# A change to a kernel

A Trainium2 kernel in raw Bass. Each change is traced through the code before it is run; then its result is given, and at the end why.

## The inputs

From the reference program:

~~~python
D_MODEL = 1024
BATCH = 1
SEQ = 1024
DEPTH = 2
CHUNK = 64
Q_BLOCK = 128
HEAD_DIM = 64
ROT_DIM = HEAD_DIM // 4
ROPE_THETA = 500000.0
EPS = 1e-6
N_FOX_HEADS = 8
N_DSA_HEADS = 8
N_IDX_HEADS = 8
IDX_DIM = 64
TOPK_MAX = 256
FOX_W = N_FOX_HEADS * HEAD_DIM
DSA_W = N_DSA_HEADS * HEAD_DIM
EVEN_SIZES = (FOX_W, FOX_W, FOX_W, N_FOX_HEADS,
              DSA_W, HEAD_DIM, HEAD_DIM,
              N_IDX_HEADS * IDX_DIM, IDX_DIM, N_IDX_HEADS)
EVEN_IN = FOX_W * 3 + N_FOX_HEADS + DSA_W + 2 * HEAD_DIM + N_IDX_HEADS * IDX_DIM + IDX_DIM + N_IDX_HEADS
EVEN_MIX = FOX_W + DSA_W
N_SWA_HEADS = 16
N_SWA_KV = 2
WINDOW = 128
WINDOW_CHUNKS = WINDOW // CHUNK
ODD_SIZES = (N_SWA_HEADS * HEAD_DIM, N_SWA_KV * HEAD_DIM, N_SWA_KV * HEAD_DIM)
ODD_IN = N_SWA_HEADS * HEAD_DIM + 2 * N_SWA_KV * HEAD_DIM
ODD_MIX = N_SWA_HEADS * HEAD_DIM
D_FF = 2816
CONV_W = 3
N_EVEN = (DEPTH + 1) // 2
N_ODD = DEPTH // 2
kernel_name = 'hybrid_fox_dsa_swa_convffn'
F32 = jnp.float32
def setup_inputs(seed: int = 0) -> dict:
    key = jax.random.key(seed)
    ks = jax.random.split(key, 16)
    n = jax.random.normal
    x = n(ks[0], (BATCH, SEQ, D_MODEL), F32)
    positions = (jax.random.randint(ks[1], (BATCH, 1), 0, 4096)
                 + jnp.arange(SEQ)[None, :]).astype(jnp.int32)
    norm_gains = 1.0 + 0.05 * n(ks[2], (DEPTH, 4, D_MODEL), F32)
    even_w_in = n(ks[3], (N_EVEN, D_MODEL, EVEN_IN), F32) * D_MODEL ** -0.5
    even_b_forget = 3.0 + 0.5 * n(ks[4], (N_EVEN, N_FOX_HEADS), F32)
    even_w_out = n(ks[5], (N_EVEN, EVEN_MIX, D_MODEL), F32) * EVEN_MIX ** -0.5
    odd_w_qkv = n(ks[6], (N_ODD, D_MODEL, ODD_IN), F32) * D_MODEL ** -0.5
    odd_sinks = 0.5 * n(ks[7], (N_ODD, N_SWA_HEADS), F32)
    odd_w_out = n(ks[8], (N_ODD, ODD_MIX, D_MODEL), F32) * ODD_MIX ** -0.5
    ffn_w_in = n(ks[9], (DEPTH, D_MODEL, 2 * D_FF), F32) * D_MODEL ** -0.5
    ffn_conv_w = n(ks[10], (DEPTH, CONV_W, 2 * D_FF), F32) * CONV_W ** -0.5
    ffn_conv_b = 0.01 * n(ks[11], (DEPTH, 2 * D_FF), F32)
    ffn_w_out = n(ks[12], (DEPTH, D_FF, D_MODEL), F32) * D_FF ** -0.5
    return {'x': x, 'positions': positions, 'norm_gains': norm_gains,
            'even_w_in': even_w_in, 'even_b_forget': even_b_forget, 'even_w_out': even_w_out,
            'odd_w_qkv': odd_w_qkv, 'odd_sinks': odd_sinks, 'odd_w_out': odd_w_out,
            'ffn_w_in': ffn_w_in, 'ffn_conv_w': ffn_conv_w, 'ffn_conv_b': ffn_conv_b,
            'ffn_w_out': ffn_w_out}
def setup_inputs(seed=0):
    import zlib
    import numpy as np
    out = dict(_drawn_inputs(seed))
    spreads = {}
    factors = {'odd_sinks': 8.0, 'ffn_conv_b': 4.343}
    for name, (base, spread) in spreads.items():
        noise = np.random.default_rng([zlib.crc32(name.encode()), seed]).standard_normal(out[name].shape)
        drawn = base * np.exp(spread * noise) if base else spread * noise
        out[name] = __import__('jax').numpy.asarray(drawn.astype(out[name].dtype))
    for name, factor in factors.items():
        out[name] = (out[name] * factor).astype(out[name].dtype)
    return out
~~~

## The kernel

This version passes the check below. Parts that the changes do not touch are left out, as marked.

~~~python
from contextlib import ExitStack
from itertools import accumulate
import numpy as np
import concourse.bass as bass
from concourse import mybir
F32 = mybir.dt.float32
F32R = mybir.dt.float32r
BF16 = mybir.dt.bfloat16
I32 = mybir.dt.int32
U32 = mybir.dt.uint32
ALU = mybir.AluOpType
ACT = mybir.ActivationFunctionType
AX = mybir.AxisListType
P = 128
T = 1024
# ... lines 16 to 19 left out
HD = 64
# ... lines 21 to 33 left out
K_ID, K_TRI, K_SWA, K_DSA1, K_CHUNK = 0, 128, 256, 512, 640
K_FREQ, K_EPS, K_ONE, K_NROW, K_BIT, K_END = 768, 769, 770, 771, 780, 812
# ... lines 36 to 68 left out
    def sem(self, name):
        Stage.used.append(self.nc.alloc_semaphore(f"{self.name}_{name}"))
        return Stage.used[-1]
# ... lines 72 to 90 left out
def pack_hi(act, q_pack, x, r):
    own, _ = halves(r)
    return act.activation(q_pack[own, :], x[own, :], ACT.Copy)
def pack_lo(dve, q_pack, x, r):
    own, other = halves(r)
    return dve.tensor_tensor(q_pack[other, :], x[own, :], q_pack[own, :].bitcast(F32), ALU.subtract)
def packed_scores(pe, out, q, k_hi, k_lo):
    pe.matmul(out, q, k_hi, start=True, stop=False)
    return pe.matmul(out, q, k_lo, start=False, stop=True)
# ... lines 100 to 113 left out
class FrontWeights:
    N_KEY, N_MISC, N_IQ, N_FQK, N_DQ, N_FV = 0, 1, 2, 6, 14, 18
    N_ALL = N_FV + 4
    FV_AT = (2, 3, 0, 1)
    EARLY = 2
    def __init__(self, st, w):
# ... lines 120 to 123 left out
        self.hi_done, self.lo_done, self.prod_done = st.sem("hi_done"), st.sem("lo_done"), st.sem("prod_done")
# ... lines 125 to 136 left out
    def load(self, sp, n):
        if n >= 2:
            sp.wait_ge(self.lo_done, n - 1)
        for c, width, to in self.pieces(n):
            sp.dma_start(self.raw[n % 2][:, :, to:to + width], self.w[:, :, c:c + width]).then_inc(self.w_in[n % 2], 16)
    def hi(self, sc, n):
        sc.wait_ge(self.w_in[n % 2], 16 * sum(len(self.pieces(m)) for m in range(n % 2, n + 1, 2)))
        if n >= 4:
            sc.wait_ge(self.prod_done, n - 3)
        sc.activation(self.w_hi[:, n % 4], self.raw[n % 2][:], ACT.Copy).then_inc(self.hi_done, 1)
    def lo(self, pool, n):
# ... lines 148 to 150 left out
        lo.then_inc(self.lo_done, 1)
# ... lines 152 to 157 left out
    def first_lo(self, pe, n, act):
        out = self.prod[n][:, 0:HALF]
        pe.wait_ge(self.lo_done, n + 1)
# ... lines 161 to 165 left out
def setup_stage(nc, block, g, x, positions, norm_gains, conv_w, conv_b, b_forget, consts, gain, act, fw):
    with Stage(nc, "setup") as st:
# ... lines 168 to 183 left out
        turned, hi_done, lo_done = st.sem("turned"), st.sem("hi_done"), st.sem("lo_done")
# ... lines 185 to 188 left out
        def _(sp):
            xv = x[0].rearrange("(b p) d -> p b d", p=P)
            for b in range(TB):
                sp.dma_start(xin[:, b, :], xv[:, b, :]).then_inc(x_in[b], 16)
                if b == 0:
                    sp.dma_start(g.const[:], consts).then_inc(const_in, 16)
# ... lines 195 to 213 left out
        def _(sc):
# ... lines 215 to 221 left out
            def hi(b):
                sc.wait_ge(turned, b + 1)
# ... lines 224 to 252 left out
        def _(pe):
            pe.wait_ge(const_in, 16)
            ident = g.const[:, K_ID:K_ID + P]
            def turn(b):
                pe.wait_ge(h_ready, b + 1)
                if b >= 3:
                    pe.wait_ge(lo_done, (1, 2, 4, 5, 6)[b - 3])
                for k in range(KT):
                    mm = pe.transpose(room(b)[:, k, :], h[:, b % 4, k * P:(k + 1) * P], ident)
                mm.then_inc(turned, 1)
# ... lines 263 to 267 left out
            for what, i in SETUP_PE:
# ... lines 269 to 272 left out
                elif what == "hi":
                    if i == 0:
                        pe.wait_ge(lo_done, TB // 2)
# ... lines 276 to 279 left out
        def _(dve):
# ... lines 281 to 306 left out
            def lo(b):
                dve.wait_ge(hi_done, b + 1)
                dve.tensor_tensor(act.block(act.lo, b), room(b)[:], act.block(act.hi, b).bitcast(F32),
                                  ALU.subtract).then_inc(lo_done, 1)
            def norm(b):
# ... lines 312 to 314 left out
                if b >= 4:
                    dve.wait_ge(turned, b - 3)
# ... lines 317 to 343 left out
def even_front_stage(nc, block, g, fw, act, fqk, dq, fv, kk, dv, iw, isc, packs, select, rounds, pre, heads):
    N_KEY, N_MISC, N_IQ, N_FQK, N_DQ, N_FV = fw.N_KEY, fw.N_MISC, fw.N_IQ, fw.N_FQK, fw.N_DQ, fw.N_FV
    ROPED = [N_KEY] + [N_IQ + i for i in range(4)] + [N_DQ + i for i in range(4)]
# ... lines 347 to 356 left out
    qp, k_hi, k_lo = packs
    def dest(n):
        if n == N_KEY:
            return kk[:]
        if n == N_MISC:
            return misc
        return dq[:, n - N_DQ, :] if n >= N_DQ else fqk[:, n - N_FQK, :] if n >= N_FQK else iq[:, n - N_IQ, :]
# ... lines 364 to 366 left out
    with Stage(nc, "front") as st:
        w_hi, w_lo, prod = fw.w_hi, fw.w_lo, fw.prod
        aux = [st.ps(f"aux{s}", [P, T]) for s in range(2)]
        hi_done, lo_done, prod_done, taken = fw.hi_done, fw.lo_done, fw.prod_done, st.sem("taken")
        swapped = [st.sem(f"swapped{i}") for i in range(2)]
        cleared, cos_done, sin_done, rope_done = (st.sem(x) for x in ("cleared", "cos_done", "sin_done", "rope_done"))
        misc_turned, misc_taken = st.sem("misc_turned"), st.sem("misc_taken")
        key_hi, key_lo, q_hi, q_lo = st.sem("key_hi"), st.sem("key_lo"), st.sem("q_hi"), st.sem("q_lo")
        dots_done, rel_done, summed = st.sem("dots_done"), st.sem("rel_done"), st.sem("summed")
        forget_step, forget_exp, stored = st.sem("forget_step"), st.sem("forget_exp"), st.sem("stored")
        ones_set, fv_done, fv_taken = st.sem("ones_set"), st.sem("fv_done"), st.sem("fv_taken")
# ... lines 378 to 398 left out
        def _(sp):
            def swap(n):
                r = ROPED.index(n)
                sp.wait_ge(taken, n + 1)
                if r == 0:
                    sp.wait_ge(cleared, 1)
                elif n < N_DQ:
                    sp.wait_ge(rope_done, r)
                else:
                    sp.wait_ge(cleared, 2)
# ... lines 409 to 425 left out
        def _(sc):
            def hi(n):
                fw.hi(sc, n)
            def take(n):
                sc.wait_ge(prod_done, n + 1)
# ... lines 431 to 440 left out
                sc.activation(dest(n), prod[n % 2][:], ACT.Copy).then_inc(taken, 1)
            def pack_head(i, r):
# ... lines 443 to 445 left out
                pack_hi(sc, qp[(2 * i + r) % 4], iq[:, i, :], r).then_inc(q_hi, 1)
# ... lines 447 to 458 left out
            for r in range(2):
                sc.activation(k_hi[HD * r:HD * r + HD, :], kk[0:HD, :], ACT.Copy).then_inc(key_hi, 1)
# ... lines 461 to 466 left out
            sc.activation(forget, forget, ACT.Ln, bias=g.const[0:NH, K_ONE:K_ONE + 1]).then_inc(forget_exp, 1)
# ... lines 468 to 479 left out
            def pre_pack(b):
                h = b if b < 2 else (b - 3) // 2
                if b == 0:
                    sc.wait_ge(lo_done, fw.N_ALL)
                if b < 2:
                    pack_hi(sc, pre.q[h], heads[h][0], h % 2).then_inc(pre_hi, 1)
                elif b == 2:
                    sc.activation(pre.mask_id[:], ident, ACT.Copy).then_inc(pre_hi, 1)
                    sc.activation(pre.mask[:], g.const[:, K_TRI:K_TRI + P], ACT.Copy).then_inc(pre_hi, 1)
                elif b <= 6:
                    own, other = halves(h % 2)
                    if b < 6:
                        sc.activation(pre.k_hi[h][own if b % 2 else other, :], heads[h][2][own, :], ACT.Copy).then_inc(pre_hi, 1)
# ... lines 493 to 502 left out
            for b in range(TB):
                sc.wait_ge(ones_set, b + 2)
# ... lines 505 to 514 left out
        def _(pool):
            pool.wait_ge(fw.act_ready, TB)
            pool.memset(rot_in_fqk, 0.0).then_inc(cleared, 1)
            pool.memset(dv[:, :, HD:VW], 1.0).then_inc(ones_set, 1)
            for n in [*range(2, BY_DVE[0]), *range(BY_DVE[-1] + 1, fw.N_ALL)]:
                if n == BY_DVE[-1] + 1:
                    pool.wait_ge(lo_done, n)
                fw.lo(pool, n)
                if n == N_DQ:
                    pool.wait_ge(dots_done, len(steps))
                    pool.memset(rot_in_fv, 0.0).then_inc(cleared, 1)
            def set_ones(b):
                pool.wait_ge(rope_done, ROPED.index(N_DQ) + 1 + min(3, (NH * VW * (b + 1) - 1) // T))
                pool.memset(fv[:, b, :, HD:VW], 1.0).then_inc(ones_set, 1)
# ... lines 529 to 532 left out
            def pre_keys(h, i, r):
                own = halves(h % 2)[0]
# ... lines 535 to 539 left out
            pool.wait_ge(ones_set, 2)
# ... lines 541 to 544 left out
            pool.wait_ge(ones_set, 4)
# ... lines 546 to 549 left out
            pool.wait_ge(ones_set, 6)
# ... lines 551 to 555 left out
            pool.wait_ge(ones_set, TB + 1)
            own = halves(1)[0]
# ... lines 558 to 563 left out
        def _(pe):
# ... lines 565 to 570 left out
            def dots(n):
                h, b = steps[n]
                if n % NB == 0:
                    pe.wait_ge(q_lo, h + 1)
# ... lines 575 to 579 left out
            def project(n, scores=None):
# ... lines 581 to 591 left out
                pe.wait_ge(lo_done, n + 1)
                for k in range(KT):
                    mm = lo_weight_pass(pe, outs, w_lo[:, n % 4, k, :], [x[:, k, :] for x in x_hi], k == KT - 1)
                    if k == KT - 1:
                        mm.then_inc(prod_done, 1)
# ... lines 597 to 603 left out
            pe.wait_ge(key_lo, 2)
# ... lines 605 to 622 left out
            pe.wait_ge(lo_done, N_FV + 2)
# ... lines 624 to 628 left out
            pe.wait_ge(lo_done, N_FV + 4)
# ... lines 630 to 637 left out
        def _(dve):
# ... lines 639 to 641 left out
            def rope_part(n, part):
                r, dst, turned = ROPED.index(n) + 1, dest(n), turned_buffer(n)
# ... lines 644 to 646 left out
                elif part == 1:
                    dve.tensor_tensor(turned, turned, g.sin[:], ALU.mult).then_inc(sin_done, 1)
                else:
                    dve.wait_ge(cos_done, r)
                    dve.wait_ge(sin_done, r)
                    dve.tensor_tensor(dst, dst, turned, ALU.add).then_inc(rope_done, 1)
            def pack_head(i, r):
                dve.wait_ge(q_hi, 2 * i + r + 1)
                pack_lo(dve, qp[(2 * i + r) % 4], iq[:, i, :], r).then_inc(q_lo, 1)
# ... lines 656 to 688 left out
            for r in range(2):
                dve.wait_ge(key_hi, r + 1)
                dve.tensor_tensor(k_lo[HD * r:HD * r + HD, :], kk[0:HD, :], k_hi[0:HD, :].bitcast(F32), ALU.subtract).then_inc(key_lo, 1)
# ... lines 692 to 698 left out
            def weight_lo(n):
                dve.wait_ge(hi_done, n + 1)
                dve.wait_ge(lo_done, n)
                dve.tensor_tensor(w_lo[:, n % 4], fw.raw[n % 2][:], w_hi[:, n % 4].bitcast(F32), ALU.subtract).then_inc(lo_done, 1)
# ... lines 703 to 725 left out
    pre.hi_done, pre.lo_done, pre.bias_in, pre.fv_done, pre.fv_taken = pre_hi, pre_lo, pre_bias, fv_done, fv_taken
# ... lines 727 to 729 left out
KB = 1024
class OddFront:
    N_KEY, N_Q, N_V, N_ALL = 0, 1, 9, 10
    ROPED = list(range(9))
    COLUMN = [C_OK] + [C_OQ + P * i for i in range(8)] + [C_OV]
    PAIRS, ROWS = 4, 8
    NG = 4 * TB
# ... lines 737 to 741 left out
    EARLY = 2
    def __init__(self, nc, g, st, base, act, new_act, w, sinks, early, w_mix, mix_rows, x_src, x_mid, gains, ps, stats, x_in, x_out, gain_in,
                 sq1, iv1, sq2, iv2, mixed, summed, h_ready):
# ... lines 745 to 748 left out
        self.sq1, self.iv1, self.sq2, self.iv2 = sq1, iv1, sq2, iv2
        self.mixed, self.summed, self.h_ready = mixed, summed, h_ready
        def at(nm, shape, dt, offset):
            return nc.alloc_sbuf_tensor_at(f"odd_{nm}", shape, dt, offset=offset)
        K = base
# ... lines 754 to 756 left out
        W = K + 64 * KB
        self.raw = [at(f"raw{i}", [P, KT, P], F32, W + 4 * KB * (2 + i)) for i in range(2)]
        ring = [at(f"w_hi{i}", [P, KT, P], F32R, W + 16 * KB * i) for i in range(2)]
        self.w_hi = early[0] + [ring[n % 2] for n in range(self.EARLY, self.N_ALL)]
        ring = [at(f"w_lo{i}", [P, KT, P], F32R, W + 16 * KB * i + 4 * KB) for i in range(2)]
        self.w_lo = early[1] + [ring[n % 2] for n in range(self.EARLY, self.N_ALL)]
        self.pT = [at(f"probT{i}", [P, self.PAIRS, P], F32, W + 2 * KB * (2 + i)) for i in range(2)]
        self.o = at("o", [P, 2, 2 * self.PAIRS, HD], F32, W + 8 * KB)
        self.o_hi = at("o_hi", [P, KT, P], F32R, W + 12 * KB)
        self.o_lo = at("o_lo", [P, KT, P], F32R, W + 16 * KB)
        self.h = at("h", [P, D], F32, W + 20 * KB)
        self.junk = at("junk", [P, D], BF16, W + 24 * KB)
        k_at = K + 90 * KB + 512
        self.k_hi = [at(f"k_hi{i}", [P, T], F32R, k_at + 4 * KB * i) for i in range(2)]
        self.k_lo = [at(f"k_lo{i}", [P, T], F32R, k_at + 4 * KB * (2 + i)) for i in range(2)]
        v_at = k_at + 16 * KB
        self.v_even = at("v_even", [P, TB, 2, VW], F32, v_at)
        self.v_odd = at("v_odd", [P, TB - 1, 2, VW], F32, v_at + 4 * TB * 2 * VW)
        fm_at = k_at + 24 * KB
# ... lines 776 to 782 stand in the diff
        self.mx, self.arg, self.es, self.den, self.inv = (
            at(x, [P] + rows, F32, small + 96 + 128 * i) for i, x in enumerate(("mx", "arg", "es", "den", "inv")))
        self.shift, self.nsink8 = at("shift", [P] + rows, F32R, small + 736), at("nsink8", [P, 8], F32, small + 864)
        self.ss, self.var, self.rstd = stats
        self.tmp, self.half = ([at(f"{x}{i}", [P, TB], F32, K + 90 * KB + 384 + 64 * j + 32 * i) for i in range(2)] for j, x in enumerate(("tmp", "half")))
        self.link, self.links = st.sem("link"), 0
        self.x, self.t = g.sin, g.cos
        self.qp = at("q", [P, 2, 2, KT, 4, 2, CHUNK], F32R, new_act.offset)
        self.prod, self.aux = [ps[0], ps[1]], [ps[2], ps[3]]
        self.S, self.ST = ([ps[i][:, HALF * h:HALF * h + HALF] for h in range(2)] for i in (0, 1))
        self.O, self.U, self.Y = ps[2][:, 0:HALF], ps[2][:, HALF:T], ps[3]
        self.w_in, self.sink_in = [st.sem(f"w_in{s}") for s in range(2)], st.sem("sink_in")
        self.hi_done, self.lo_done, self.prod_done, self.taken = st.sem("whi"), st.sem("wlo"), st.sem("prod_done"), st.sem("taken")
        self.swapped = [st.sem(f"swapped{i}") for i in range(2)]
        self.cleared, self.cos_done, self.sin_done, self.rope_done = (st.sem(x) for x in ("cleared", "cos_done", "sin_done", "rope_done"))
        self.v_turned, self.v_taken, self.ones_set, self.sink_ready = (st.sem(x) for x in ("v_turned", "v_taken", "ones_set", "sink_ready"))
# ... lines 799 to 805 stand in the diff
        self.o_turned, self.o_hi_done, self.o_lo_done = st.sem("o_turned"), st.sem("o_hi_done"), st.sem("o_lo_done")
        self.root1, self.root2 = st.sem("root1"), st.sem("root2")
        self.y_done, self.y_taken = st.sem("y_done"), st.sem("y_taken")
        self.h_turned, self.h_hi_done, self.h_lo_done = st.sem("h_turned"), st.sem("h_hi_done"), st.sem("h_lo_done")
        self.uses = []
        for n in range(4 * TB + 14):
            if n % 4 == 3 and n // 4 < TB:
# ... lines 813 to 821 left out
    def dest(self, n):
        return self.fm[n % 3]
# ... lines 824 to 827 left out
    def values_of(self, c, kv):
        if c == 0:
            return self.v_even[0:CHUNK, 0, kv, :]
        return self.v_even[:, c // 2, kv, :] if c % 2 else self.v_odd[:, c // 2 - 1, kv, :]
    def queries_of(self, i, c):
        return self.qp[:, c // 8, c % 2, i, c // 2 % 4].rearrange("p s q -> p (s q)")
    def group_queries(self, n):
        kv, c = self.where(n)
        return self.qp[:, c // 8, c % 2, self.PAIRS * kv:self.PAIRS * kv + self.PAIRS, c // 2 % 4]
    def pack_views(self, n, h, r):
        x = self.dest(n)[:, HALF * h:HALF * h + HALF].rearrange("p (b t q) -> p t b q", t=2, q=CHUNK)
# ... lines 839 to 849 left out
    def sync(self, sp, load_up):
        wv = self.w.rearrange("(k p) c -> p k c", p=P)
        def swap(r):
            n = self.ROPED[r]
            sp.wait_ge(self.taken, n + 1)
            if r == 0:
                sp.wait_ge(self.cleared, 2)
# ... lines 857 to 859 left out
            swap_halves(sp, self.swap[r % 2], self.dest(n), self.swapped[r % 2])
        for n in range(self.EARLY, self.N_ALL):
            if n >= self.EARLY + 2:
                swap(n - self.EARLY - 2)
                sp.wait_ge(self.lo_done, n - 1 - self.EARLY)
            sp.dma_start(self.raw[n % 2][:], wv[:, :, self.COLUMN[n]:self.COLUMN[n] + P]).then_inc(self.w_in[n % 2], 16)
            if n == self.EARLY + 1:
                sp.dma_start(self.sink[:].rearrange("p i s -> p (i s)"), self.sinks.partition_broadcast(P)).then_inc(self.sink_in, 16)
        for r in range(self.N_ALL - self.EARLY - 2, len(self.ROPED)):
            swap(r)
        sp.wait_ge(self.prod_done, self.N_ALL)
        for k in range(KT):
            for i, r in enumerate(self.mix_rows(k)):
                sp.dma_start(self.mraw[k][HD * i:HD * i + HD, :], self.w_mix[r:r + HD, :]).then_inc(self.m_in[k], 16)
        sp.wait_ge(self.q_lo, 32)
        sp.wait_ge(self.v_turned, 2)
# ... lines 876 to 891 stand in the diff
                sp.wait_ge(self.x_out[(b - 1) % 2], 16 * ((b - 1) // 2 + 1))
                sp.wait_ge(self.h_ready, b)
            sp.dma_start(self.x[:], rows[b]).then_inc(self.x_in[b % 2], 16)
            if b == TB - 2:
                load_up(0)
                load_up(1)
    def scalar(self, sc, split_w):
        N_KEY, N_V, N_Q, N_ALL, NG = self.N_KEY, self.N_V, self.N_Q, self.N_ALL, self.NG
        def hi(n):
            sc.wait_ge(self.w_in[n % 2], 16 * ((n - self.EARLY) // 2 + 1))
            sc.wait_ge(self.prod_done, n - 1)
            sc.activation(self.w_hi[n][:], self.raw[n % 2][:], ACT.Copy).then_inc(self.hi_done, 1)
# ... lines 904 to 910 stand in the diff
        def pack_keys():
            sc.wait_ge(self.rope_done, 1)
            for kv in range(2):
                for r in range(2):
                    sc.activation(self.k_hi[kv][HD * r:HD * r + HD, :], self.dest(N_KEY)[HD * kv:HD * kv + HD, :], ACT.Copy).then_inc(self.key_hi, 1)
        def pack_queries(n):
            sc.wait_ge(self.rope_done, self.ROPED.index(n) + 1)
            for h in range(2):
                for r in range(2):
                    q, x = self.pack_views(n, h, r)
                    pack_hi(sc, q, x, r).then_inc(self.q_hi, 1)
        def exp(n):
            nk = self.keys_of(self.where(n)[1])
            sc.wait_ge(self.ST_ready, n + 1)
            if n >= 2:
                sc.wait_ge(self.O_ready, n - 1)
            sc.activation(self.pT[n % 2][0:nk].rearrange("p a b -> p (a b)"), self.ST[n % 2][0:nk, :], ACT.Exp, scale=0.125).then_inc(self.exp_done, 1)
        def sink_exp(n):
            sc.wait_ge(self.arg_ready, n + 1)
            if n >= self.ROWS:
                sc.wait_ge(self.den_ready, n - self.ROWS + 1)
            sc.activation(self.es[:, n % self.ROWS, :], self.arg[:, n % self.ROWS, :], ACT.Exp).then_inc(self.es_done, 1)
# ... lines 933 to 970 left out
        for n in range(N_Q, N_V):
            take(n)
            if n + 2 < N_ALL:
# ... lines 974 to 976 left out
        pack_queries(N_V - 1)
        take(N_V)
        for n in range(self.LAST_SLOT):
            if n < NG:
# ... lines 981 to 997 left out
        part_hi("h", 2 * TB - 4)
        second(TB - 1)
        part_hi("h", 2 * TB - 3)
        split_w(2)
        part_hi("h", 2 * TB - 2)
        part_hi("h", 2 * TB - 1)
# ... lines 1004 to 1050 stand in the diff
            if 0 <= b < self.BY_POOL and i < 2:
                root(b, i)
    def rsqrt(self, pool, i, b, ready):
        v, y, t, half = (x[i][:, b:b + 1] for x in (self.var, self.rstd, self.tmp, self.half))
        def link(ins):
            self.links += 1
            ins.then_inc(self.link, 1)
# ... lines 1058 to 1067 left out
    def tensor(self, pe):
        N_KEY, N_V, N_Q, N_ALL, NG = self.N_KEY, self.N_V, self.N_Q, self.N_ALL, self.NG
        act, ident = self.act, self.g.const[:, K_ID:K_ID + P]
        H = [slice(h * HALF, (h + 1) * HALF) for h in range(2)]
        def turn_values(i):
            pe.wait_ge(self.taken, N_V + 1)
            for b in range(TB - i):
                mm = pe.transpose(self.aux[i][:, b * P:(b + 1) * P], self.dest(N_V)[:, b * P + CHUNK * i:(b + 1) * P + CHUNK * i], ident)
            mm.then_inc(self.v_turned, 1)
        def project(n):
            left = slice(1, 2)
            if n >= self.EARLY:
                pe.wait_ge(self.hi_done, n + 1 - self.EARLY)
# ... lines 1081 to 1083 left out
            for k in range(KT):
                hi_weight_passes(pe, outs, self.w_hi[n][:, k, :], [x[:, k, :] for x in x_hi], [x[:, k, :] for x in x_lo], k == 0)
                if k == 1 and n == N_V:
                    scores(0)
                if k == 4 and n == N_V:
                    scores(1)
            if n >= self.EARLY:
                pe.wait_ge(self.lo_done, n + 1 - self.EARLY)
            for k in range(KT):
                mm = lo_weight_pass(pe, outs, self.w_lo[n][:, k, :], [x[:, k, :] for x in x_hi], k == KT - 1)
            mm.then_inc(self.prod_done, 1)
        def scores(n):
            kv, c = self.where(n)
            if n == 0:
                pe.wait_ge(self.taken, N_ALL - 1)
                pe.wait_ge(self.key_hi, 4)
                pe.wait_ge(self.q_lo, 16)
            if n == 2:
                pe.wait_ge(self.q_lo, 32)
            if n >= 2:
                pe.wait_ge(self.mx_ready, n - 1)
            for u in range(self.PAIRS):
                out = self.S[n % 2][:, u * P:u * P + self.keys_of(c)]
                mm = pe.matmul(out, self.queries_of(self.PAIRS * kv + u, c), self.k_hi[kv][:, self.window(c)], start=True, stop=True)
            mm.then_inc(self.S_ready, 1)
        def turned_scores(n):
            kv, c = self.where(n)
# ... lines 1111 to 1131 stand in the diff
            for u in range(self.PAIRS):
                mm = pe.matmul(self.O[:, u * VW:(u + 1) * VW], self.pT[n % 2][0:nk, u, :], self.values_of(c, kv), start=True, stop=True)
            mm.then_inc(self.O_ready, 1)
        def mix(b, k):
            pe.wait_ge(self.m_lo[k % 2], k // 2 + 1)
            pe.wait_ge(self.o_lo_done, 2 * b + 1 + k // 4)
            if b and k == 0:
# ... lines 1139 to 1142 left out
        for n in range(N_ALL):
# ... lines 1144 to 1147 left out
        for n in range(self.LAST_SLOT + 1):
            if n + 3 < NG:
                scores(n + 3)
            if n < NG:
# ... lines 1152 to 1155 left out
            if 1 <= n <= NG:
# ... lines 1157 to 1161 left out
    def turn_parts(self, pe, n):
        ident = self.g.const[:, K_ID:K_ID + P]
# ... lines 1164 to 1183 left out
    def vector(self, dve, up_lo):
        N_KEY, N_V, N_Q, N_ALL, NG, g = self.N_KEY, self.N_V, self.N_Q, self.N_ALL, self.NG, self.g
        def rope(n):
            i = self.ROPED.index(n)
            r, dst, turned = i + 1, self.dest(n)[:], self.swap[i % 2][:]
            dve.wait_ge(self.swapped[i % 2], 64 * (i // 2 + 1))
            dve.tensor_tensor(dst, dst, g.cos[:], ALU.mult).then_inc(self.cos_done, 1)
            dve.tensor_tensor(turned, turned, g.sin[:], ALU.mult).then_inc(self.sin_done, 1)
            dve.wait_ge(self.cos_done, r)
            dve.wait_ge(self.sin_done, r)
            dve.tensor_tensor(dst, dst, turned, ALU.add).then_inc(self.rope_done, 1)
        def pack_keys():
# ... lines 1196 to 1203 stand in the diff
                    dve.wait_ge(self.q_hi, 4 * (n - N_Q) + 2 * h + r + 1)
                    q, x = self.pack_views(n, h, r)
                    pack_lo(dve, q, x, r).then_inc(self.q_lo, 1)
        def greatest(n):
            kv, c = self.where(n)
            dve.wait_ge(self.S_ready, n + 1)
            dve.tensor_reduce(self.mx[:, n % self.ROWS, :], self.S[n % 2].rearrange("p (u k) -> p u k", u=self.PAIRS)[:, :, 0:self.keys_of(c)],
                              AX.X, ALU.max).then_inc(self.mx_ready, 1)
            dve.wait_ge(self.mx_ready, n + 1)
            row, pairs = n % self.ROWS, slice(self.PAIRS * kv, self.PAIRS * kv + self.PAIRS)
            if n >= self.ROWS:
                dve.wait_ge(self.ST_ready, n - self.ROWS + 1)
                dve.wait_ge(self.es_done, n - self.ROWS + 1)
            dve.scalar_tensor_tensor(out=self.shift[:, row, :], in0=self.mx[:, row, :], scalar=-1.0, in1=self.nsink8[:, pairs],
                                     op0=ALU.mult, op1=ALU.min).then_inc(self.shift_ready, 1)
            dve.wait_ge(self.shift_ready, n + 1)
            dve.scalar_tensor_tensor(out=self.arg[:, row, :], in0=self.shift[:, row, :].bitcast(F32), scalar=0.125, in1=self.nsink[:, pairs],
                                     op0=ALU.mult, op1=ALU.subtract).then_inc(self.arg_ready, 1)
        def normalise(n):
            kv, c = self.where(n)
            sums = self.O[:, 0:self.PAIRS * VW].rearrange("p (u c) -> p u c", c=VW)
            one = lambda x: x[:, n % self.ROWS, :].rearrange("p (u c) -> p u c", c=1)
# ... lines 1226 to 1229 left out
            dve.reciprocal(self.inv[:, n % self.ROWS, :], self.den[:, n % self.ROWS, :]).then_inc(self.inv_ready, 1)
            dve.wait_ge(self.inv_ready, n + 1)
            if n >= 4:
                dve.wait_ge(self.o_turned, 2 * (n // 4 - 1) + kv + 1)
            dve.tensor_tensor(self.o[:, c % 2, 4 * kv:4 * kv + 4, :], sums[:, :, 0:HD], one(self.inv).to_broadcast([P, self.PAIRS, HD]),
# ... lines 1235 to 1243 left out
        def weights_lo(k):
            dve.wait_ge(self.m_hi, k + 1)
            dve.tensor_tensor(self.mlo[k][:], self.mraw[k][:], self.mhi[k][:].bitcast(F32), ALU.subtract).then_inc(self.m_lo[0], 1)
        def first(b):
            if b == 0:
                dve.wait_ge(self.gain_in, 32)
            if b >= self.BY_POOL:
                dve.wait_ge(self.root1, b - self.BY_POOL + 1)
                dve.reciprocal(self.rstd[0][:, b:b + 1], self.var[0][:, b:b + 1]).then_inc(self.iv1, 1)
            dve.wait_ge(self.iv1, b + 1)
# ... lines 1254 to 1258 left out
        def second(b):
            if b >= self.BY_POOL:
                dve.wait_ge(self.root2, b - self.BY_POOL + 1)
                dve.reciprocal(self.rstd[1][:, b:b + 1], self.var[1][:, b:b + 1]).then_inc(self.iv2, 1)
            dve.wait_ge(self.iv2, b + 1)
# ... lines 1264 to 1487 left out
        def at(nm, shape, dt, offset):
            return nc.alloc_sbuf_tensor_at(f"pre_{nm}", shape, dt, offset=offset)
        self.k_hi = [at(f"k_hi{i}", [P, T], F32R, k_at + 4 * KB * i) for i in range(2)]
        self.k_lo = [at(f"k_lo{i}", [P, T], F32R, k_at + 4 * KB * (2 + i)) for i in range(2)]
# ... lines 1492 to 1496 left out
class MixRows:
    EARLY = 3
# ... lines 1499 to 1503 left out
        def at(nm, dt, slot):
            return nc.alloc_sbuf_tensor_at(f"mixrow_{nm}", [P, D], dt, offset=where + 4 * KB * slot)
# ... lines 1506 to 1509 left out
def causal_stage(nc, block, g, ps, heads, dsa_keys, spare, steps, select, rounds, pre, rows):
# ... lines 1511 to 1514 left out
    RING, TURNS, AHEAD, EXP_AHEAD, NP, ROWS, GRP = 4, 2, 6, 4, 6, 8, 4
# ... lines 1516 to 1522 left out
    with Stage(nc, "mix") as st:
        banks = [x[:, c:c + HALF] for x in ps for c in (0, HALF)]
        TR, O, S = banks[0:TURNS], banks[TURNS:TURNS + 2], banks[TURNS + 2:TURNS + 2 + RING]
# ... lines 1526 to 1530 left out
        q, k_hi, k_lo, negc, mask_id, mask = pre.q, list(pre.k_hi), list(pre.k_lo), pre.negc, pre.mask_id, pre.mask
# ... lines 1532 to 1537 left out
        hi_packed, lo_packed, key_hi, key_lo, k_hi_packed, k_lo_packed = (
            st.sem(x) for x in ("hi_packed", "lo_packed", "key_hi", "key_lo", "k_hi_packed", "k_lo_packed"))
# ... lines 1540 to 1557 left out
        def pack_head_hi(act, h, what):
            x, r, k = heads[h]
            own, other = halves(r)
            if what == "own":
                act.wait_ge(S_ready, last[TB * (h - 1) - 1] + 1)
                act.activation(k_hi[h % 2][own, :], k[own, :], ACT.Copy).then_inc(k_hi_packed, 1)
            elif what == "other":
                act.activation(k_hi[h % 2][other, :], k[own, :], ACT.Copy).then_inc(k_hi_packed, 1)
# ... lines 1566 to 1568 left out
        def pack_sparse_keys(act, r):
            act.activation(k_hi[2][HD * r:HD * r + HD, :], dsa_keys, ACT.Copy).then_inc(key_hi, 1)
        def pack_head_lo(engine, h):
# ... lines 1572 to 1574 left out
            if h < NH:
                engine.wait_ge(k_hi_packed, 2 * (h - 2) + 1)
                own, other = halves(r)
# ... lines 1578 to 1612 left out
        def _(pool):
            own, other = halves(1)
            pool.wait_ge(pre.lo_done, 5)
# ... lines 1616 to 1620 left out
            for h in range(2, HEADS):
                pack_head_lo(pool, h)
                if h == KEYS_AFTER:
                    pool.wait_ge(key_hi, 2)
                    for r in range(2):
                        pool.tensor_tensor(k_lo[2][HD * r:HD * r + HD, :], dsa_keys, k_hi[2][HD:P, :].bitcast(F32), ALU.subtract).then_inc(key_lo, 1)
            pool.wait_ge(lo_packed, HEADS - 2)
        @block.tensor
        def _(pe):
            def scores(j):
                n, c, e = parts[j]
                h, b, ks = steps[n]["h"], steps[n]["b"], key_slot(steps[n]["h"])
                if j == first[TB * h] and h < 2:
                    pe.wait_ge(pre.hi_done, h + 6)
                    pe.wait_ge(pre.lo_done, h + 4)
# ... lines 1636 to 1639 left out
                if j == FOX_PARTS:
                    pe.wait_ge(key_lo, 2)
# ... lines 1642 to 1647 left out
                pe.matmul(out, queries, k_lo[ks][:, c:e], start=False, stop=True).then_inc(S_ready, 1)
# ... lines 1649 to 1682 left out
        def _(act):
            def exp(n):
                nk = steps[n]["nk"]
                act.wait_ge(S_taken, last[n] + 1)
                act.activation(prob[:, n % NP, 0:nk], prob[:, n % NP, 0:nk], ACT.Exp,
                               bias=low[:, n % ROWS, last[n] - first[n]:last[n] - first[n] + 1], scale=-1.0).then_inc(exp_done, 1)
# ... lines 1689 to 1695 left out
            for j in range(NPARTS):
                if j == 2:
                    own, other = halves(1)
                    act.activation(k_hi[1][other, :], heads[1][2][own, :], ACT.Copy).then_inc(first_other, 1)
                if j in ROW_HI_AT:
                    act.wait_ge(row_in, 16 * rows.EARLY)
# ... lines 1702 to 1714 left out
        def _(dve):
            def bias_max(j):
# ... lines 1717 to 1727 left out
                dve.tensor_tensor_reduce(prob[:, n % NP, c:e], S[j % RING][:, 0:e - c], bias(n, c, e), -0.125,
                                         low[:, n % ROWS, i - 1:i] if i else BIG, ALU.add, ALU.min,
                                         low[:, n % ROWS, i:i + 1]).then_inc(S_taken, 1)
# ... lines 1731 to 1736 left out
            def normalise(grp):
# ... lines 1738 to 1743 left out
                dve.tensor_tensor(x["o"][:, x["b"]:x["b"] + GRP, x["col"]:x["col"] + HD], sums[:, :, 0:HD],
                                  inv.to_broadcast([P, GRP, HD]), ALU.mult).then_inc(O_taken, 1)
# ... lines 1746 to 1763 left out
            dve.wait_ge(row_lo, rows.EARLY)
# ... lines 1765 to 1769 left out
def trunk_stage(nc, g, name, layer, act, w_mix, mix_rows, w_in, w_out, gains, x_src, x_mid, x_dst, onward, ps, odd_mixer=None, ahead=None, heads=None, rows=None):
# ... lines 1771 to 1773 left out
    NP = 7 * NS
# ... lines 1775 to 1779 left out
    EARLY = rows.EARLY if rows else 0
# ... lines 1781 to 1783 left out
    def at(nm, shape, dt, offset):
        t = nc.alloc_sbuf_tensor_at(f"{name}_{nm}", shape, dt, offset=offset)
        size = int(np.prod(shape[1:])) * (2 if dt == BF16 else 4)
        ends[0] = max(ends[0], offset + size)
        return t
    if odd_mixer:
        G, SMALL, RING, Y, RAW = base, base + 90 * KB, base + 90 * KB + 512, base + 114 * KB + 512, base + 122 * KB + 512
        odd_input, act = act, act_halves(nc, "odd_act", base + 130 * KB + 512)
    else:
        RING, RAW, Y, G = base, base + 24 * KB, base + 32 * KB, base + 40 * KB
# ... lines 1794 to 1860 left out
    with Stage(nc, name) as st:
# ... lines 1862 to 1865 left out
        if not odd_mixer:
            mhi_done, mlo_done, rt1, rt2 = st.sem("mhi_done"), st.sem("mlo_done"), st.sem("rt1"), st.sem("rt2")
            row_landed = [st.sem(f"row_landed{k}") for k in range(EARLY, KT)]
            o_turned, o_hi, o_lo = st.sem("o_turned"), st.sem("o_hi"), st.sem("o_lo")
            turned, hi_done, lo_done, mix_ready = st.sem("turned"), st.sem("hi_done"), st.sem("lo_done"), st.sem("mix_ready")
# ... lines 1871 to 1873 left out
        iv1, mixed, summed, iv2, h_ready = st.sem("iv1"), st.sem("mixed"), st.sem("summed"), st.sem("iv2"), st.sem("h_ready")
# ... lines 1875 to 1893 left out
        out_sq1, out_rt1, out_iv1, out_mixed, out_summed = (st.sem(f"out_{x}") for x in ("sq1", "rt1", "iv1", "mixed", "summed"))
        out_gained = st.sem("out_gained")
        if onward:
            out_sq2, out_rt2, out_iv2, out_h, out_turned, out_hi, out_lo = (
                st.sem(f"out_{x}") for x in ("sq2", "rt2", "iv2", "h", "turned", "hi", "lo"))
# ... lines 1899 to 1966 left out
        def wait_act(eng):
            eng.wait_ge(odd.h_lo_done, 2 * TB) if odd else eng.wait_ge(lo_done, TB)
# ... lines 1969 to 1979 left out
        with nc.Block() as block:
            @block.sync
            def _(sp):
# ... lines 1983 to 1995 left out
                def load_up(u):
                    if u >= 2:
                        sp.wait_ge(up_lo, u - 1)
                    elif odd:
                        sp.wait_ge(odd.O_taken, odd.NG)
# ... lines 2001 to 2048 left out
                def mix_loads():
                    for k in range(EARLY, KT):
                        sp.dma_start(flat(raw_mix(k)), rows.w[k * P:(k + 1) * P, :]).then_inc(row_landed[k - EARLY], 16)
# ... lines 2052 to 2119 left out
            def _(sc):
# ... lines 2121 to 2188 left out
                def out_first(b):
# ... lines 2190 to 2192 left out
                    if b < TB // 2:
                        sc.wait_ge(o21_done, b + 1)
                        sc.wait_ge(o22_done, b + 1)
                        src, shift = c2[:, b, :], g.const[:, K_EPS:K_EPS + 1]
                    else:
                        sc.wait_ge(o12_done, b - TB // 2 + 1)
                        sc.wait_ge(part_ready, 1)
                        src, shift = out_bank(P3, b - TB // 2), std1[:, b - TB // 2:b - TB // 2 + 1]
# ... lines 2201 to 2883 left out
def build(nc, x, positions, norm_gains, even_w_in, even_b_forget, even_w_out, odd_w_qkv, odd_sinks, odd_w_out,
# ... lines 2885 to 2889 left out
    with Stage(nc, "main") as st:
        g.const = st.sb("const", [P, K_END])
# ... lines 2892 to 2900 left out
        const, TRI, CH = g.const, K_TRI, K_CHUNK
# ... lines 2902 to 2969 left out
~~~

## The check

Each version is built for the chip and then run in the instruction-level simulator with its race detector on. The run must end, and the outputs must be finite and agree with the reference within bounds. A version can fail by a data race, a semaphore race, a deadlock, NaN or inf, wrong values, a read of memory that it has not written, or a refusal by the build. The simulator fills memory that was never written with NaN and refuses most reads of bytes that still belong to an earlier tile.

## Change 1, to the kernel above

~~~diff
--- before.py
+++ after.py
@@ -776,7 +776,8 @@
         self.swap = [at(f"swap{i}", [P, T], F32, v_at + 4 * KB * i) for i in range(2)]
         self.fm = [at(f"fm{i}", [P, T], F32, fm_at + 4 * KB * i) for i in range(3)]
         self.g1, self.g2 = at("g1", [P, D], F32, fm_at), at("g2", [P, D], F32, fm_at + 4 * KB)
-        self.shifted = [at(f"shifted{i}", [P, self.PAIRS * P], F32R, a) for i, a in enumerate((W, W + 2 * KB, fm_at + 8 * KB, fm_at + 10 * KB))]
+        self.diag = [at(f"diag{i}", [P, self.PAIRS, P], F32R, a) for i, a in enumerate((W, W + 2 * KB, fm_at + 8 * KB))]
+        self.ones = at("ones", [P, P], F32R, fm_at + 10 * KB)
         small = fm_at + 12 * KB
         self.sink, self.nsink = at("sink", [P, 8, 2], F32, small), at("nsink", [P, 8], F32, small + 64)
         rows = [self.ROWS, self.PAIRS]
@@ -799,7 +800,7 @@
         self.key_hi, self.key_lo, self.q_hi, self.q_lo = (st.sem(x) for x in ("key_hi", "key_lo", "q_hi", "q_lo"))
         self.S_ready, self.mx_ready, self.shift_ready, self.arg_ready, self.es_done = (
             st.sem(x) for x in ("S_ready", "mx_ready", "shift_ready", "arg_ready", "es_done"))
-        self.shift_in, self.copy_ready, self.key_one = [st.sem(f"shift_in{i}") for i in range(4)], st.sem("copy_ready"), st.sem("key_one")
+        self.diag_ready = st.sem("diag_ready")
         self.ST_ready, self.exp_done, self.O_ready, self.den_ready, self.inv_ready, self.O_taken = (
             st.sem(x) for x in ("ST_ready", "exp_done", "O_ready", "den_ready", "inv_ready", "O_taken"))
         self.m_in, self.m_hi, self.m_lo = [st.sem(f"m_in{k}") for k in range(KT)], st.sem("m_hi"), [st.sem(f"m_lo{i}") for i in range(2)]
@@ -876,16 +877,7 @@
         sp.dma_start(self.g1[:], self.gains[0].partition_broadcast(P)).then_inc(self.gain_in, 16)
         sp.dma_start(self.g2[:], self.gains[1].partition_broadcast(P)).then_inc(self.gain_in, 16)
         rows = self.x_src.rearrange("(b p) d -> b p d", p=P)
-        def move_shift(n):
-            sp.wait_ge(self.shift_ready, n + 1)
-            if n >= 4:
-                sp.wait_ge(self.ST_ready, n - 3)
-            for u in range(self.PAIRS):
-                sp.dma_start(self.shifted[n % 4][HD:HD + 1, u * P:u * P + P].bitcast(F32), self.shift[:, n % self.ROWS, u:u + 1].bitcast(F32),
-                             allow_slow_non_contiguous=True).then_inc(self.shift_in[n % 4], 16)
         for b in range(TB):
-            for n in range(4 * b + 7 if b else 0, min(4 * b + 11, self.NG)):
-                move_shift(n)
             if b == 0:
                 sp.wait_ge(self.rope_done, len(self.ROPED))
             else:
@@ -904,7 +896,7 @@
         def take(n):
             sc.wait_ge(self.prod_done, n + 1)
             if n == 3:
-                sc.wait_ge(self.key_lo, 2)
+                sc.wait_ge(self.key_lo, 4)
             if n >= 4:
                 sc.wait_ge(self.q_lo, 4 * (n - 3))
             sc.activation(self.dest(n)[:], self.prod[n % 2][:], ACT.Copy).then_inc(self.taken, 1)
@@ -1004,47 +996,35 @@
     def gpsimd(self, pool):
         for i in range(2):
             pool.memset(self.swap[i][:], 0.0).then_inc(self.cleared, 1)
-        pool.wait_ge(self.cleared, 2)
-        for kv in range(2):
-            pool.tensor_copy(self.k_lo[kv][HD:HD + 1, :], self.g.const[HD:HD + 1, K_ONE:K_ONE + 1].to_broadcast([1, T])).then_inc(self.key_one, 1)
-        pool.wait_ge(self.key_one, 2)
         for n in range(self.EARLY, self.N_ALL):
             pool.wait_ge(self.hi_done, n + 1 - self.EARLY)
             pool.tensor_tensor(self.w_lo[n][:], self.raw[n % 2][:], self.w_hi[n][:].bitcast(F32), ALU.subtract).then_inc(self.lo_done, 1)
-        def copy_queries(n):
-            if n == 0:
-                pool.wait_ge(self.prod_done, self.N_V)
-                pool.wait_ge(self.q_hi, 16)
-            if n == 2:
-                pool.wait_ge(self.q_lo, 32)
-            if n >= 4:
-                pool.wait_ge(self.ST_ready, n - 3)
-            out, x = self.shifted[n % 4][0:HD, :].rearrange("p (u s q) -> p u s q", u=self.PAIRS, s=2), self.group_queries(n)
-            for r in range(2):
-                pool.tensor_copy(out[:, :, r, :], x[HD * r:HD * r + HD, :, r, :].bitcast(F32)).then_inc(self.copy_ready, 1)
-                pool.wait_ge(self.copy_ready, 2 * n + r + 1)
+        def make_diagonal(n):
+            pool.wait_ge(self.shift_ready, n + 1)
+            if n >= 3:
+                pool.wait_ge(self.ST_ready, n - 2)
+            pool.tensor_tensor(self.diag[n % 3][:], self.g.const[:, K_ID:K_ID + P].rearrange("p (u q) -> p u q", u=1).to_broadcast([P, self.PAIRS, P]),
+                               self.shift[:, n % self.ROWS, :].bitcast(F32).rearrange("p (u q) -> p u q", q=1).to_broadcast([P, self.PAIRS, P]),
+                               ALU.mult).then_inc(self.diag_ready, 1)
         def low_weights(k):
             pool.wait_ge(self.m_hi, k + 1)
             for c in range(0, D, D // 4):
                 w = slice(c, c + D // 4)
                 lo = pool.tensor_tensor(self.mlo[k][:, w], self.mraw[k][:, w], self.mhi[k][:, w].bitcast(F32), ALU.subtract)
             lo.then_inc(self.m_lo[1], 1)
-            pool.wait_ge(self.m_lo[1], k // 2 + 1)
         def root(b, i):
             pool.wait_ge((self.sq1, self.sq2)[i], b + 1)
             self.rsqrt(pool, i, b, (self.iv1, self.iv2)[i])
-            pool.wait_ge((self.iv1, self.iv2)[i], b + 1)
-        pool.wait_ge(self.lo_done, self.N_ALL - self.EARLY)
-        copy_queries(0)
-        copy_queries(1)
         pool.wait_ge(self.rope_done, len(self.ROPED))
+        pool.tensor_copy(self.ones[:], self.g.const[:, K_ONE:K_ONE + 1].to_broadcast([P, P])).then_inc(self.ones_set, 1)
+        for n in range(2):
+            make_diagonal(n)
         pool.memset(self.v_even[:, :, :, HD:VW], 1.0).then_inc(self.ones_set, 1)
         pool.memset(self.v_odd[:, :, :, HD:VW], 1.0).then_inc(self.ones_set, 1)
-        pool.wait_ge(self.ones_set, 2)
-        copy_queries(2)
+        make_diagonal(2)
         for n in range(self.LAST_SLOT):
             if n + 3 < self.NG:
-                copy_queries(n + 3)
+                make_diagonal(n + 3)
             if n in self.POOL_LO:
                 low_weights(self.POOL_LO[n])
             b, i = divmod(n - 9, 4)
@@ -1111,21 +1091,22 @@
             nk, keys = self.keys_of(c), self.window(c)
             if n == 0:
                 pe.wait_ge(self.taken, N_ALL)
-                pe.wait_ge(self.key_lo, 2)
-                pe.wait_ge(self.key_one, 2)
+                pe.wait_ge(self.key_lo, 4)
+                pe.wait_ge(self.ones_set, 1)
             if n >= 2:
                 pe.wait_ge(self.exp_done, n - 1)
             out = self.ST[n % 2][0:nk, :]
-            pe.matmul(out.rearrange("p (u s q) -> p u s q", u=self.PAIRS, s=2), self.k_hi[kv][:, keys], self.group_queries(n), start=True, stop=False)
-            pe.wait_ge(self.copy_ready, 2 * n + 2)
-            pe.wait_ge(self.shift_in[n % 4], 64 * (n // 4 + 1))
-            pe.matmul(out, self.k_lo[kv][0:HD + 1, keys], self.shifted[n % 4][0:HD + 1, :], start=False, stop=True).then_inc(self.ST_ready, 1)
+            turned = out.rearrange("p (u s q) -> p u s q", u=self.PAIRS, s=2)
+            pe.matmul(turned, self.k_hi[kv][:, keys], self.group_queries(n), start=True, stop=False)
+            pe.matmul(turned, self.k_lo[kv][:, keys], self.group_queries(n), start=False, stop=False)
+            pe.wait_ge(self.diag_ready, n + 1)
+            pe.matmul(out, self.ones[:, 0:nk], self.diag[n % 3].rearrange("p u q -> p (u q)"), start=False, stop=True).then_inc(self.ST_ready, 1)
         def values(n):
             kv, c = self.where(n)
             nk = self.keys_of(c)
             pe.wait_ge(self.exp_done, n + 1)
             if n == 0:
-                pe.wait_ge(self.ones_set, 2)
+                pe.wait_ge(self.ones_set, 3)
                 pe.wait_ge(self.v_taken, 1)
             if n >= 1:
                 pe.wait_ge(self.O_taken, n)
@@ -1196,8 +1177,9 @@
             dve.wait_ge(self.key_hi, 4)
             for kv in range(2):
                 own = slice(HD * kv, HD * kv + HD)
-                dve.tensor_tensor(self.k_lo[kv][0:HD, :], self.dest(N_KEY)[own, :], self.k_hi[kv][own, :].bitcast(F32),
-                                  ALU.subtract).then_inc(self.key_lo, 1)
+                for r in range(2):
+                    dve.tensor_tensor(self.k_lo[kv][HD * r:HD * r + HD, :], self.dest(N_KEY)[own, :], self.k_hi[kv][own, :].bitcast(F32),
+                                      ALU.subtract).then_inc(self.key_lo, 1)
         def pack_queries(n):
             for h in range(2):
                 for r in range(2):
~~~

### Trace

Step 1. The hunks, in order.
- Hunk 1: `shifted` (four tiles of 2 KiB at W, W+2K, fm_at+8K, fm_at+10K) becomes three `diag` tiles [P, 4, P] F32R at the first three addresses, plus `ones` [P, P] F32R at fm_at+10K.
- Hunk 2: `shift_in`, `copy_ready` and `key_one` go; `diag_ready` arrives.
- Hunk 3: sync loses `move_shift`.
- Hunk 4: `take(3)` waits `key_lo` 4 instead of 2.
- Hunk 5: gpsimd loses the ones row of `k_lo`, `copy_queries`, and the own waits on `cleared`, `key_one`, `m_lo[1]`, `iv1`/`iv2`, `lo_done` and `ones_set`; it gains the `ones` copy and `make_diagonal`.
- Hunk 6: tensor runs three matmuls per group into `ST[n % 2]`; `ones_set` is waited at 1 and 3.
- Hunk 7: vector writes `k_lo` on both 64-partition halves, four increments.

Step 2. Arithmetic of the new scores. `diag[p,u,q] = ident[p,q] * shift[p,u]`, so `ones[:, 0:nk]` transposed times `diag` gives, for each key row and column (u,q), `shift[q,u]`. Column order is u then q, and the query position is (s q), so `turned` and `out` agree. The old path added the same shift through partition 64 of `k_lo`. `shift` is F32R already, and multiplying by 1 or 0 keeps it. start is True, False, False and stop is False, False, True over one bank per group. The values come out as before.

Step 3. Does `k_lo` now hold what a 128-row matmul needs? `for r in range(2)` writes `k_lo[kv][HD * r:HD * r + HD, :]` from `dest(N_KEY)[own, :]` and `k_hi[kv][own, :]`; both inputs start on the same partition, 64·kv. kv 0 and 1 with r 0 and 1 make four increments, and `pe.wait_ge(self.key_lo, 4)` takes them all. Key data sits in fm[0]; it is overwritten by `take(3)` (3 % 3 = 0), which now waits `key_lo` 4. Closed by that hunk.

Step 4. Space for the new tiles. `diag` is 4·128·4 = 2048 bytes each, `ones` is 512 bytes, all inside the old `shifted` extents. fm_at+8K is the start of `fm[2]` (columns 0 to 511 as 4-byte words), and fm_at+10K is `fm[2]` columns 512 to 639. W is the place of ring `w_hi[0]`, 4 KiB, used by even n, last by n = 8.

Step 5. Is W free when `diag[0]` and `diag[1]` are written? Pool waits `rope_done` 9. `rope(8)` follows `swapped`, which follows `taken` 9, which follows `prod_done` 9, the last matmul of `project(8)`. PE matmuls complete in program order, so all PE reads of `w_hi[8]` are finished; Pool's own read of it, for `w_lo[8]`, is finished too, because `project(8)` waits `lo_done` 7 before its low-weight pass. Project 9 uses the other ring tile at W+16K. Closed.

Step 6. Is `diag[2]` safe over `fm[2]`? `make_diagonal(2)` waits `shift_ready` 3. That comes from `greatest(2)` after `S_ready` 3, from `scores(2)`, which has `pe.wait_ge(self.q_lo, 32)`. With all 32 low packs done, nothing reads `fm[2]` any more. Closed by the `n == 2` wait in `scores`.

Step 7. Is `ones` equally safe over `fm[2]`? Who uses `fm[2]` last: `dest(n)` is `self.fm[n % 3]`, queries are n = 1..8, and 8 % 3 = 2. So the last query block, n = 8, lives in `fm[2]`. Its readers are `pack_queries(N_V - 1)` on ScalarE, whose first line is `sc.wait_ge(self.rope_done, self.ROPED.index(n) + 1)` = 9, and the vector engine's `pack_queries(8)`, which waits `q_hi` 4·7+2h+r+1, that is 29 to 32. `pack_views(n, h, r)` takes `self.dest(n)[:, HALF * h:HALF * h + HALF]`; h = 1 is columns 512 to 1023, which contains columns 512 to 639. The remainder of `pack_views` is left out, but its `t=2, q=CHUNK` split goes over the whole half, and r selects the partition halves in `pack_hi`/`pack_lo`.

Now the Pool side, in order:
`pool.wait_ge(self.rope_done, len(self.ROPED))` = 9, then at once
`pool.tensor_copy(self.ones[:], ...)` over 128 partitions, columns 512 to 639.

The release event of the Pool write is exactly the release event of the ScalarE reads. Neither waits on the other.

Step 8. Could an earlier Pool wait imply the packs? The preceding loop waits `hi_done` up to 8, the increment of `hi(9)`. The loop over `range(N_Q, N_V)` issues hi(n+2), so hi(9) falls at n = 7, ahead of `pack_queries(8)` in ScalarE's stream. That gives nothing after `rope_done` 9. The old code guarded the place: `copy_queries(2)` held `pool.wait_ge(self.q_lo, 32)`, and Pool first wrote the tile at fm_at+10K for n = 3, later still. Both waits left with the removed block: `q_lo` 32 and `q_hi` 16 are not waited anywhere in the new gpsimd. So Pool writes 1.0 into `fm[2]` while ScalarE and later VectorE still read query values from it. The pair is unordered on every schedule. On time as well, the copy is a single short instruction, while the four ScalarE packs and the four subtractions follow `rope_done` 9 one after another, so the h = 1 reads likely see the ones.

Step 9. Remaining places. `ones_set` 1: the `ones` copy is the first increment on Pool, the two memsets come later on the same engine behind `shift_ready` 2, which needs `scores(1)`; the wait for 3 counts all. No second engine increments it in the printed lines.

Removed `m_lo[1]` and `iv` waits: the increments stay with the last of Pool's instructions, and the consumers still wait them. `tmp` and `half` go by column b, so a next root does not reuse a column. The link waits inside `rsqrt` are left out.

Reuse of `shift` rows: `dve.wait_ge(self.ST_ready, n - self.ROWS + 1)` follows `diag_ready`, which follows Pool's read. `diag[n % 3]` waits `ST_ready` n-2, group n-3 done: n = 3 waits 1, n = 31 waits 29. Closed.

Step 10. Deadlock? `make_diagonal(0)` and `(1)` need `scores(0)` and `(1)`, which sit inside `project(9)` and need `q_lo` 16 only; neither needs `ones_set`. `make_diagonal(2)` needs `mx_ready` 1. Its `scores(2)` call is likely in left-out lines, as the slot loop issues n + 3. Nothing printed waits on Pool in a circle.

Step 11. Weighing. Step 7 is certain: the write of `ones` and the reads of `fm[2]` by the last query packing have no order between them. It is met during the run, and wrong values would come only afterwards. The forecast is that the race detector stops the version at that pair.

Verdict before the run: it fails with a data race (chance of passing: 4 in 100).

### Result

The version failed with a data race.

~~~text
RaceCondition: Single-core race (core 0)
WRITE(odd_ones_16013) without proper synchronization with prior op READ(odd_fm2_16007) which is Activation instruction #1130, but this WRITE is only synchronized with Activation instructions through #1127.
Prior Instruction I-16657 : ACT Activation out=[dt.float32r@odd_q_16027_set+11776:[[16384, 64], [4096, 2], [128, 4], [1, 64]]] in=[dt.float32@odd_fm2_16007_set+512:[[1024, 64], [64, 2], [128, 4], [1, 64]], 0, 1, 0] func=ActivationFunctionType.Copy  update:S[l1_q_hi]++1
Current Instruction I-18367 :  PL TensorCopy wait:S[l1_rope_done]>=9 out=[dt.float32r@odd_ones_16013_set:[[128, 128], [1, 128]]] in=[dt.float32@main_const_set+770:[[812, 128], [0, 128]]]  update:S[l1_ones_set]++1
~~~

## Trying a fix

Steps 7 and 8 found it: Activation instruction #1130 reads `odd_fm2` from column 512 for `q_hi`, while Pool's write of `odd_ones` waits only for `l1_rope_done` 9. Pool must wait `q_lo` 32, which also covers VectorE's reads and the later `diag[2]`.

~~~diff
--- before.py
+++ after.py
@@ -1017,4 +1017,5 @@
             self.rsqrt(pool, i, b, (self.iv1, self.iv2)[i])
         pool.wait_ge(self.rope_done, len(self.ROPED))
+        pool.wait_ge(self.q_lo, 32)
         pool.tensor_copy(self.ones[:], self.g.const[:, K_ONE:K_ONE + 1].to_broadcast([P, P])).then_inc(self.ones_set, 1)
         for n in range(2):
~~~

Each low pack waits for its `q_hi` count, so `q_lo` 32 orders all reads of `fm[2]` before the copy. The new risk is a circle, but ScalarE packs block 8 before `take(N_V)` and no printed pack waits for a diagonal. The left-out VectorE order and a fault among the removed Pool waits, hidden until now, remain possible. Passing is likely. Chance of passing: 85 in 100.

The patched version passed the check.

The pass confirms that `q_lo` 32 ahead of the copy removes the race and closes no circle, and the check found no second fault behind it; the patched version was not run on a chip. The patch cures the fault. It also orders more than the fault needs: `make_diagonal(0)` and `make_diagonal(1)`, which write at `W`, now wait too. Those two calls could stand ahead of the wait. The VectorE order was left out, as the try says.

## Why change 1 failed

A release that lets both a reader and a writer start orders neither against the other: the writer must wait for the reads to finish. The passing kernel did so, since `copy_queries(2)` on Pool held `pool.wait_ge(self.q_lo, 32)` and the shift DMA waited for `shift_ready`.

A chip is exposed too: the Trainium skill's architecture page calls unsynchronised access by independent engines a real hazard, and late packs would read 1.0 as queries (not run).

The trace in hindsight. Step 7 decided it, with step 8 showing that the removed `q_lo` 32 wait had been the guard.

Two details are false. Step 2 says that the values come out as before, but the new `k_lo` matmul takes the packed queries whole, so it adds a small low-times-low term that the old copies, likely of the `q_hi` halves since `halves` is left out, did not have. Step 10 says that `make_diagonal(0)` and `(1)` "need `q_lo` 16 only"; `scores(0)` also waits `taken` 9 and `key_hi` 4. Its conclusion of no printed circle stands, and the patched version ended its run.

Step 8 placed `hi(9)` at n = 7 through left-out lines, and step 10 guessed where `scores(2)` is called. Step 8's timing remark, that the h = 1 reads likely see the ones, was not tested. The patched version keeps the new key layout, the diagonal matmuls and, apart from `q_lo` 32, the dropped Pool waits, so the check found no fault in those parts.

To carry over. When a change puts a new constant or tile over a buffer that is about to be retired, list that buffer's last readers and writers on every engine, and check that the new write is ordered after they finish, directly or through other waits, and not only after the event that also releases them.
